# A change to a kernel

A Trainium2 kernel in raw Bass. Each change is traced through the code before it is run; then its result is given, and at the end why.

## The inputs

From the reference program:

~~~python
D_MODEL = 1024
BATCH = 1
SEQ = 512
DEPTH = 1
MEM_LEN = 256
CONV_W = 512
CONV_WIDTH = 3
ATT_HEADS = 8
ATT_DH = 64
ATT_W = ATT_HEADS * ATT_DH
MOBA_BLOCK = 256
MOBA_TOPK = 3
Q_CHUNK = 16
MEM_HEADS = 4
MEM_DH = 128
MEM_W = MEM_HEADS * MEM_DH
NUM_BUCKETS = 32
MAX_EXACT = NUM_BUCKETS // 2
MAX_DISTANCE = 1024
D_FF = 2816
FFN_CONV_WIDTH = 3
N_BRANCHES = 3
RMS_EPS = 1e-6
NEG = -1e30
IN_SPLITS = [CONV_W, CONV_W, CONV_W, ATT_W, ATT_W, ATT_W, MEM_W, D_MODEL, D_MODEL, D_MODEL]
IN_COLS = sum(IN_SPLITS)
IN_OFFSETS = list(np.cumsum(IN_SPLITS)[:-1])
SSD_EXPAND = 2
SSD_D_INNER = SSD_EXPAND * D_MODEL
SSD_HEAD_DIM = 64
SSD_N_HEADS = SSD_D_INNER // SSD_HEAD_DIM
SSD_N_GROUPS = 4
SSD_D_STATE = 128
SSD_CONV = 4
SSD_CHUNK = 128
SSD_CONV_DIM = SSD_D_INNER + 2 * SSD_N_GROUPS * SSD_D_STATE
ATT_HEAD_DIM = 64
ATT_N_HEADS = D_MODEL // ATT_HEAD_DIM
ATT_N_KV = 4
ATT_WINDOW = 128
ATT_BLOCK = 128
ATT_SCALE = ATT_HEAD_DIM ** -0.5
ROPE_THETA = 500000.0
MOE_TOP_K = 2
def setup_inputs(seed=0):
    out = dict(first_inputs(seed))
    for name, value in second_inputs(seed + 1).items():
        if name != "x":
            out[name + "_2"] = value
    return out
def setup_inputs(seed=0):
    import zlib
    import numpy as np
    out = dict(_drawn_inputs(seed))
    spreads = {}
    factors = {'g_mem': 5.799,
     'b_gate': 8.0,
     'ffn_conv_b': 5.062,
     'norm1_g_2': 5.168,
     'conv_b_2': 4.745,
     'ssd_norm_g_2': 6.269,
     'q_norm_g_2': 8.0,
     'k_norm_g_2': 8.0,
     'sinks_2': 64.0,
     'norm2_g_2': 4.455,
     'b_router_group_2': 8.0,
     'b_router_expert_2': 8.0,
     'd_skip_2': 32.673}
    for name, (base, spread) in spreads.items():
        noise = np.random.default_rng([zlib.crc32(name.encode()), seed]).standard_normal(out[name].shape)
        drawn = base * np.exp(spread * noise) if base else spread * noise
        out[name] = __import__('jax').numpy.asarray(drawn.astype(out[name].dtype))
    for name, factor in factors.items():
        out[name] = (out[name] * factor).astype(out[name].dtype)
    return out
~~~

## The kernel

This version passes the check below. Parts that the changes do not touch are left out, as marked.

~~~python
import math
from contextlib import ExitStack
import numpy as np
import concourse.bass as bass
from concourse import mybir
F32 = mybir.dt.float32
F32R = mybir.dt.float32r
BF16 = mybir.dt.bfloat16
I32 = mybir.dt.int32
ACT = mybir.ActivationFunctionType
ALU = mybir.AluOpType
# ... lines 12 to 19 stand in the diff
SLOTS = ["q", "k", "v", "qm", "mk", "mv", "cc", "cv", "cb", "yconv", "ga0", "ga1", "yattn", "gb0", "gb1",
         "ymem", "gc0", "gc1", "out0", "out1"]
# ... lines 22 to 25 left out
COLS = [("g_pre_mix", 8), ("g_mem", 8), ("b_gate", 24), ("conv_mix", 12), ("g_pre_ffn", 8), ("ffn_w", 132),
        ("ffn_b", 44), ("norm1_g", 8), ("conv_w", 96), ("conv_b", 24), ("norm2_g", 8)]
# ... lines 28 to 34 stand in the diff
        out[n] = (at, w)
        at += w
# ... lines 37 to 42 left out
        self.name, self.half, self.kind = name, half, kind
        self.place, self.slot, self.free = None, None, ()
# ... lines 45 to 47 left out
        self.place, self.free = None, ()
def names(kind, *slots):
    return [Chunk(n, h, kind) for n in slots for h in range(2)]
def weight_plan(WRo, Fo):
# ... lines 52 to 68 left out
    def read_by(p):
        name, j = p.key
        if name[0] == "y":
            return "acc", ("y", name[1:], 2 * j + 1)
        if name in ("v", "mv", "q0", "q1", "kv"):
            return ("acc", (name, 1 if name == "mv" else 3)) if j == 3 else ("w_read", p.key)
        if name[:3] == "out":
            return ("acc", ("out", 3, int(name[3]))) if j == 3 else ("w_read", p.key)
        if name[:2] == "oo":
            return ("acc", ("oo", 3, int(name[2]))) if j == 1 else ("w_read", p.key)
        if name[:4] == "down":
            return ("acc", ("dn", 3, 1)) if 4 * int(name[4]) + j >= 18 else ("w_read", p.key)
        if name[0] == "z":
            return "acc", ("zt", int(name[1]), 3)
        return "acc", p.key
# ... lines 84 to 106 left out
        c.slot, c.place = i % 2, WRo + 2048 * (i % 2)
        c.free = emptied(early[i - 2]) if i > 1 else ()
# ... lines 109 to 112 left out
        c.place = WRo + 2048 * c.slot
# ... lines 114 to 117 left out
    ps = [p for p in parts if id(p.chunk) in firsts]
    for i, p in enumerate(ps):
        p.place = WRo + 4096 + 2048 * (i % 4)
        p.free = (read_by(ps[i - 4]),) if i > 3 else ()
# ... lines 122 to 124 left out
        p.place = WRo + 8192 + 2048 * (i % 2)
        p.free = (read_by(xs[i - 2] if i > 1 else ps[i - 4]),)
    zs = [p for c in second for p in c.parts if p.key[0][0] == "z"]
    for i, p in enumerate(zs):
        p.place = WRo + (12288 if i % 2 else 4096)
        p.free = (read_by(zs[i - 2]),) if i > 1 else (("acc", ("y", "mem", 7)) if i else ("acc", ("cm", 3)),)
    for i, p in enumerate(thirds):
        p.place = WRo + 4096 + 2048 * (i % 4)
        p.free = (read_by(thirds[i - 4] if i > 3 else zs[-1] if i < 2 else xs[i - 4]),)
    gates = [p for c in fourth for p in c.parts if p.key[0][0] == "g"]
    for i, p in enumerate(gates):
        p.place = WRo + 6144 + 2048 * (i % 3)
# ... lines 137 to 144 stand in the diff
        self.make, self.sems, self.value, self.made = make, {}, {}, False
        self.n = {}
# ... lines 147 to 150 left out
    def tick(self, name, key=0, by=1):
        self.n[name] = self.n.get(name, 0) + by
        if self.made:
            assert self.value[name, key] == self.n[name], (name, key)
            return self.sem(name), by
        assert (name, key) not in self.value, (name, key)
        self.value[name, key] = self.n[name]
        return None, by
    def at(self, name, key=0):
        return (self.sem(name), self.value[name, key]) if self.made else (name, 0)
# ... lines 161 to 166 left out
    def wait_ge(self, sem, value):
        if self.seen.get(id(sem), 0) < value:
            self.seen[id(sem)] = value
            self.i.wait_ge(sem, value)
# ... lines 171 to 195 left out
def two_layers(nc, dram, out):
    ctx = ExitStack()
    with ctx:
        def sem(name):
            return ctx.enter_context(nc.semaphore("s_" + name))
        ev = Events(sem)
        at, tick = ev.at, ev.tick
# ... lines 203 to 208 left out
        Xo, HTo, MGo, GBo = alloc(4096), alloc(4096), alloc(4096), alloc(1024)
        WRo = alloc(16384)
        Fo = alloc(0)
# ... lines 212 to 215 left out
        for o, n in dict.fromkeys(spots):
            with nc.sbuf_tensor(f"pad_{o}_{n}", [128, o], F32) if o else ExitStack():
                with nc.sbuf_tensor(f"rf_{o}_{n}", [128, n], F32R) as RF[o, n]:
                    pass
        AR = ctx.enter_context(nc.sbuf_tensor("AR", [128, 52752], F32))
        BT16 = ctx.enter_context(nc.sbuf_tensor("BT16", [128, 512], BF16))
        IA = ctx.enter_context(nc.sbuf_tensor("IA", [128, 176], I32))
        PS = ctx.enter_context(nc.psum_tensor("PS", [128, 8, 512], F32))
        banks = Banks(8)
        def area(off, n):
            return AR[:, off:off + n]
# ... lines 227 to 230 left out
        def cut(ap, a):
            return ap.rearrange("p (a b) -> p a b", a=a)
        def ps(key):
            return PS[:, banks.of.get(key, 0), :]
        CP, CC, RR, WS = area(CPo, NCOL), area(CCo, NCS), area(RRo, NROW), area(WSo, 832)
        X, MG, GB = cut(area(Xo, 4096), 4), cut(area(MGo, 4096), 8), area(GBo, 1024)
# ... lines 237 to 239 left out
        def col(key, n):
            if key not in stats:
                stats[key] = stat_at[0]
                stat_at[0] += n
                assert stat_at[0] <= 560
            return AR[:, STo + stats[key]:STo + stats[key] + n]
# ... lines 246 to 248 left out
        def cc(name):
            return CC[:, CS[name][0]:CS[name][0] + CS[name][1]]
# ... lines 251 to 257 left out
        ident, half = cc("ident"), cc("half")
# ... lines 259 to 317 left out
        GT2 = SNG
# ... lines 319 to 330 stand in the diff
        f += 288
# ... lines 332 to 336 left out
        CNT, NB, CA, CB2 = (area(f + 64 * i, 64) for i in range(4))
# ... lines 338 to 350 stand in the diff
                self.name, self.src, self.n, self.g, self.hi, self.lo, self.xn = name, src, n, g, hi, lo, xn
            def ss(self, i):
                return col(("norm", self.name), self.n)[:, i:i + 1]
        N1 = Norm("n1", X, 4, "g_pre_mix", HH, HL, XN)
# ... lines 355 to 369 left out
        def tensor(e):
# ... lines 371 to 520 left out
                    tile(f"{gate}{k // 4}", k % 4, N1, ("a_out", ("gate", 8 * bi + k)))
# ... lines 522 to 534 left out
                    tile("cc", j, N1, ("v_out" if j % 2 else "a_out", ("cc", j)))
# ... lines 536 to 544 left out
                tile(name, j, N3, ("v_out", ("cs", tix, 3)))
# ... lines 546 to 554 left out
                    tile(name, j, N1, ("v_out" if j % 2 else "a_out", (name, j)))
# ... lines 556 to 558 left out
                    tile(name, j, N, ("v_out" if j % 2 else "a_out", (name, j)), n)
# ... lines 560 to 568 left out
                    tile(f"up{s}", j, N2, ("v_out", ("uc", s, j, 2)))
# ... lines 570 to 703 left out
                    tile(f"gs{k // 4}", k % 4, N3, ("a_out", ("gate2", k)))
# ... lines 705 to 772 left out
            for k in range(8):
                tile(f"gt{k // 4}", k % 4, N3, ("a_out", ("gate2", 8 + k)))
# ... lines 775 to 777 left out
                w = cut(raw(f"ao{k // 4}", k % 4 // 2)[:, 1024 * (k % 2):1024 * (k % 2) + 1024], 8)
                plain(("ao", k), w, 8, 0, OT, ("v_out", ("gm2", 8 + k)))
            rows_out("oo", ("oo0", "oo1"), 8, G2, "gl2")
            for k in range(8):
                b, was = banks.take(("hr", k), ("a_out" if k % 2 else "v_out", ("hr", k)))
# ... lines 783 to 789 stand in the diff
            e.wait_ge(*at("wsmall"))
# ... lines 791 to 803 left out
                               start=u == 0, stop=u == i)
# ... lines 805 to 834 stand in the diff
                for q in range(2):
                    m = e.i.transpose(PS[:, b, 128 * q:128 * q + 128], hs[:, 128 * q:128 * q + 128], ident)
                m.then_inc(*tick("acc", ("ht", blk)))
                b2 = []
                for hf in range(2):
                    b, was = banks.take(("ye", blk, hf), ("a_out" if hf else "v_out", ("ye", blk, hf)))
# ... lines 841 to 856 stand in the diff
                e.wait_ge(*at("w_hi", p.key))
                src = area(p.chunk.place + p.off, p.width)
                e.i.tensor_tensor(rounded(p.place + p.width, p.width), src, rounded(p.place, p.width).bitcast(F32), ALU.subtract).then_inc(
# ... lines 860 to 881 left out
                        e.i.tensor_copy(dst[:, j, 0:n], ps((name, j))[:, 0:n]).then_inc(*tick("v_out", (name, j)))
# ... lines 883 to 904 left out
                        e.i.tensor_scalar(Pi, Pi, rs[:, i:i + 1], None, ALU.mult).then_inc(*tick("v_out", ("p1", h, i)))
# ... lines 906 to 926 left out
                        e.i.tensor_scalar(nq, nq, 128.0 ** -0.5, None, ALU.mult).then_inc(*tick("v_out", ("mm", h, q)))
# ... lines 928 to 987 left out
                    e.i.tensor_scalar(AT[:, j, :], CCB[:, j, :], c[2], None, ALU.mult).then_inc(*tick("v_out", ("a2", j)))
# ... lines 989 to 1016 left out
                    e.i.tensor_tensor(X[:, i, :], X[:, i, :], o, ALU.add).then_inc(*tick("v_out", (st, "x", i)))
# ... lines 1018 to 1075 left out
                        e.i.tensor_tensor(y, YB[:, (4 * s + j - 2) % 8, :], y, ALU.mult).then_inc(*tick("v_out", ("fm", k)))
                        e.wait_ge(*at("a_out", ("fh", k)))
                        e.i.tensor_tensor(FL[k], y, FH[k].bitcast(F32), ALU.subtract).then_inc(*tick("v_out", ("fl", k)))
# ... lines 1079 to 1086 left out
                e.i.tensor_tensor(WDL, WD, WDH.bitcast(F32), ALU.subtract).then_inc(*tick("v_out", "wdl"))
# ... lines 1088 to 1099 left out
            e.i.tensor_scalar(DT, DT, 0.0, None, ALU.max).then_inc(*tick("v_out", "dmx"))
            e.wait_ge(*at("v_out", "dmx"))
            e.i.tensor_tensor(DT, DT, DA, ALU.add).then_inc(*tick("v_out", "dt"))
            na = col("na", 32)
            e.wait_ge(*at("a_out", "na"))
            e.i.tensor_scalar(na, na, -1.0, None, ALU.mult).then_inc(*tick("v_out", "na"))
# ... lines 1106 to 1124 left out
                e.i.tensor_tensor(t1, t1, ZB[:, c % 2, :], ALU.mult).then_inc(*tick("v_out", ("fz", g, c)))
# ... lines 1126 to 1199 left out
                            e.i.tensor_copy(PV, ps(("st", g, 0))).then_inc(*tick("v_out", ("pv", g, 0)))
                        else:
                            e.wait_ge(*at("a_out", "cde"))
                            e.i.tensor_tensor(h8(PV), h8(PV), b4(CDE, c, g), ALU.mult).then_inc(*tick("v_out", ("pd", g, c)))
                            e.wait_ge(*at("v_out", ("pd", g, c)))
                            e.i.tensor_tensor(PV, PV, ps(("st", g, c)), ALU.add).then_inc(*tick("v_out", ("pv", g, c)))
# ... lines 1206 to 1215 left out
                    e.i.tensor_tensor(t1, t1, T2, ALU.add).then_inc(*tick("v_out", ("t1", g, c)))
# ... lines 1217 to 1229 left out
            e.i.tensor_copy(pf, IA[:, 0:4]).then_inc(*tick("v_out", "pf"))
# ... lines 1231 to 1235 left out
            e.i.tensor_scalar(R2, R1, 1.0 / (2 * math.pi), 12582912.0, ALU.mult, ALU.add).then_inc(*tick("v_out", "r2"))
            e.wait_ge(*at("v_out", "r2"))
            e.i.tensor_scalar(R2, R2, 12582912.0, None, ALU.subtract).then_inc(*tick("v_out", "r3"))
# ... lines 1239 to 1246 left out
            e.i.tensor_scalar(R1, R1, math.pi - 1e-6, -math.pi + 1e-6, ALU.min, ALU.max).then_inc(*tick("v_out", "ang"))
            e.wait_ge(*at("a_out", "cos"))
            e.i.tensor_tensor(COS, COS, COS, ALU.mult).then_inc(*tick("v_out", "c2"))
            e.wait_ge(*at("v_out", "c2"))
            e.i.tensor_scalar(COS, COS, -2.0, 1.0, ALU.mult, ALU.add).then_inc(*tick("v_out", "cos"))
# ... lines 1252 to 1266 left out
                    e.i.tensor_tensor(MG[:, k, :], GT2[:, k % 2, :], ps(("so", k)), ALU.mult).then_inc(
                        *tick("v_out", ("gm2", k)))
# ... lines 1269 to 1294 left out
                    e.i.tensor_tensor(va, q2, si, ALU.mult).then_inc(*tick("v_out", ("ra", i)))
                    e.i.tensor_tensor(vb, q1, si, ALU.mult).then_inc(*tick("v_out", ("rb", i)))
                    e.i.tensor_tensor(vc, q2, ci, ALU.mult).then_inc(*tick("v_out", ("rc", i)))
                    e.wait_ge(*at("v_out", ("rb", i)))
                    e.i.tensor_tensor(q1, q1, ci, ALU.mult).then_inc(*tick("v_out", ("rd", i)))
                    e.wait_ge(*at("v_out", ("rd", i)))
                    e.i.tensor_tensor(q1, q1, va, ALU.subtract).then_inc(*tick("v_out", ("re", i)))
                    e.i.tensor_tensor(q2, vb, vc, ALU.add).then_inc(*tick("v_out", ("qr", i)))
# ... lines 1303 to 1324 left out
                    e.i.tensor_reduce(nm[:, 0:1], L[:, 0:128], AX, ALU.max).then_inc(*tick("v_out", ("ma", pos)))
                    e.i.tensor_reduce(nm[:, 1:4], m3(L[:, 128:896]), AX, ALU.max).then_inc(*tick("v_out", ("mb", pos)))
# ... lines 1327 to 1330 left out
                    e.i.tensor_tensor(rs, rs, nm, ALU.add).then_inc(*tick("v_out", ("rt", pos)))
# ... lines 1332 to 1334 left out
                    e.i.tensor_scalar(L[:, 0:128], L[:, 0:128], rs[:, 0:1], None, ALU.mult).then_inc(*tick("v_out", ("pa", pos)))
# ... lines 1336 to 1345 left out
            for k in range(8):
# ... lines 1347 to 1351 left out
                e.wait_ge(*at("acc", ("ao", k)))
                e.i.tensor_tensor(GT2[:, g, :], GT2[:, g, :], ps(("ao", k)), ALU.mult).then_inc(*tick("v_out", ("gm2", n)))
                e.wait_ge(*at("v_out", ("gm2", n)))
                e.i.tensor_tensor(MG[:, k, :], MG[:, k, :], GT2[:, g, :], ALU.add).then_inc(*tick("v_out", ("ga2", n)))
                e.wait_ge(*at("a_out", ("gh2", k)))
                e.i.tensor_tensor(G2[1][k], MG[:, k, :], G2[0][k].bitcast(F32), ALU.subtract).then_inc(*tick("v_out", ("gl2", k)))
            for u in range(4):
                lows.upto(e, min(PART["oo0", 0] + u + 2, len(parts)))
# ... lines 1360 to 1366 stand in the diff
                    xi = X[:, i, 512 * h:512 * h + 512]
                    e.wait_ge(*at("acc", ("oo", i, h)))
# ... lines 1369 to 1373 left out
            e.i.tensor_copy(BT16[:, 0:128], cc("stri")).then_inc(*tick("v_out", "b16a"))
            e.i.tensor_copy(BT16[:, 128:256], cc("ones")).then_inc(*tick("v_out", "b16b"))
            for k in (0, 2, 4, 6):
                e.wait_ge(*at("acc", ("hr", k)))
                e.i.tensor_copy(HR[:, k, :], ps(("hr", k))).then_inc(*tick("v_out", ("hr", k)))
# ... lines 1379 to 1398 left out
            first("og", OG, GL, gm, cc("rev8"), 8)
# ... lines 1400 to 1405 stand in the diff
            m.then_inc(*tick("v_out", "el"))
# ... lines 1407 to 1409 left out
            first("o1st", O1, EL, v1, cc("rev64"), 64)
# ... lines 1411 to 1431 left out
            e.i.tensor_scalar(CNT, ps("rank")[:, 256:320], -float(CAP), 0.0, ALU.add, ALU.max).then_inc(*tick("v_out", "cnt"))
# ... lines 1433 to 1443 left out
            for q in range(6):
                st = 1 << q
                e.wait_ge(*at("v_out", f"sum{q}"))
                e.i.tensor_copy(b_[:, 0:st], a_[:, 0:st])
                e.i.tensor_tensor(b_[:, st:64], a_[:, st:64], a_[:, 0:64 - st], ALU.add).then_inc(*tick("v_out", f"sum{q + 1}"))
                a_, b_ = b_, a_
            incl = a_
            e.wait_ge(*at("v_out", "sum6"))
            e.i.tensor_tensor(NB, incl, NB, ALU.subtract).then_inc(*tick("v_out", "nbx"))
            e.wait_ge(*at("v_out", "nbx"))
            e.i.tensor_scalar(NB, NB, 128.0, float(NST - CAP), ALU.mult, ALU.add).then_inc(*tick("v_out", "nb"))
            e.i.tensor_tensor(S1, EL, row(cc("e32"), 64), ALU.add).then_inc(*tick("v_out", "s1a"))
# ... lines 1456 to 1459 left out
            e.i.tensor_scalar(EL, EL, CAP - 0.5, None, ALU.is_lt).then_inc(*tick("v_out", "fits"))
# ... lines 1461 to 1466 left out
            for j, oh in enumerate((O1, O2)):
# ... lines 1468 to 1470 left out
                e.wait_ge(*at("v_out", f"sp{j}"))
# ... lines 1472 to 1505 stand in the diff
        def vector_end(e):
            v1, v2 = col("v1", 4), col("v2", 4)
# ... lines 1508 to 1515 left out
        def scalar(e):
            def one_hi(e, n):
# ... lines 1518 to 1522 left out
                e.i.activation(rounded(p.place, p.width), area(p.chunk.place + p.off, p.width), ACT.Copy).then_inc(
# ... lines 1524 to 1527 left out
            def squared(N, i):
                e.i.activation(N.xn[:, i, :], N.src[:, i, :], ACT.Square, accum_out=N.ss(i)).then_inc(
# ... lines 1530 to 1612 left out
            def norm_add(st, N, free):
                def squares(i):
                    o, ss = N.xn[:, i, :], col((st, "ss", i), 4)
                    for h in range(2):
                        e.wait_ge(*at("acc", (st, i, h)))
                        e.wait_ge(*at(*free))
                        e.i.activation(o[:, 512 * h:512 * h + 512], ps((st, i, h)), ACT.Square,
                                       accum_out=ss[:, h:h + 1]).then_inc(*tick("a_out", (st, "s", i, h)))
# ... lines 1621 to 1803 left out
            def attention_2():
# ... lines 1805 to 1816 left out
                def scores(pos):
# ... lines 1818 to 1820 left out
                    for n in range(4):
                        lo_, hi_ = (0, 128) if n == 0 else (128 + 256 * (n - 1), 128 + 256 * n)
                        e.i.activation(L[:, lo_:hi_], L[:, lo_:hi_], ACT.Exp, bias=nm[:, n:n + 1],
                                       accum_out=rs[:, n:n + 1]).then_inc(*tick("a_out", ("e2", pos, n)))
# ... lines 1825 to 1828 left out
                for pos in range(16):
# ... lines 1830 to 1832 left out
                    for half_ in range(2):
# ... lines 1834 to 1837 left out
                        e.i.activation(PTT[:, s, lo_:lo_ + 128 * n_], ps(("tt2", pos, half_))[:, 0:128 * n_],
                                       ACT.Copy).then_inc(*tick("a_out", ("pt2", pos, half_)))
                    yield
            zipped(dense_2(), attention_2())
            for k in range(8):
# ... lines 1843 to 1847 left out
                e.i.activation(G2[0][k], MG[:, k, :], ACT.Copy).then_inc(*tick("a_out", ("gh2", k)))
            for u in range(4):
                highs.upto(e, min(PART["oo0", 0] + u + 2, len(parts)))
# ... lines 1851 to 1857 stand in the diff
            for k in (1, 3, 5, 7):
                e.wait_ge(*at("acc", ("hr", k)))
                e.i.activation(HR[:, k, :], ps(("hr", k)), ACT.Copy).then_inc(*tick("a_out", ("hr", k)))
            e.wait_ge(*at("v_out", "vg"))
# ... lines 1862 to 1880 stand in the diff
                e.i.activation(ye[:, 512:1024], ps(("ye", blk, 1)), ACT.Copy).then_inc(*tick("a_out", ("ye", blk, 1)))
        def pool(e):
# ... lines 1883 to 1890 left out
            def reload(src, st):
                for i in range(4):
                    e.i.dma_start(X[:, i, :], src[128 * i:128 * i + 128, :]).then_inc(*tick(f"x{i}", st, 16))
            def norm_add(st, N, store):
                def sums(i):
                    ss = col((st, "ss", i), 4)
                    for h in range(2):
                        e.wait_ge(*at("a_out", (st, "s", i, h)))
                    e.i.tensor_tensor(ss[:, 2:3], ss[:, 0:1], ss[:, 1:2], ALU.add).then_inc(*tick("p_out", (st, "a", i)))
                    e.wait_ge(*at("p_out", (st, "a", i)))
                    rstd((st, i), ss[:, 2:3], 1, 1024).then_inc(*tick("p_out", (st, "r", i)))
                sums(0)
                for i in range(4):
# ... lines 1904 to 1907 left out
                    e.wait_ge(*at("v_out", (st, "x", i)))
                    e.i.dma_start(store[128 * i:128 * i + 128, :], X[:, i, :]).then_inc(*tick(f"st{i}", st, 16))
                    norm(N, i)
            for i in range(2):
                e.i.dma_start(MEMR[:, i, :], dram["mem"][128 * i:128 * i + 128, :]).then_inc(*tick(f"mem{i}", 0, 16))
# ... lines 1913 to 1964 left out
            e.i.dma_start(MKo, dram["mask2"]).then_inc(*tick("mask2", 0, 16))
            e.i.dma_start(IA[:, 0:4], dram["pos"]).then_inc(*tick("pos", 0, 16))
            for i in range(4):
                e.wait_ge(*at("v_out", ("qs", i)))
                rstd(("q", i), col(("qs", i), 20), 20, 64).then_inc(*tick("p_out", ("qr", i)))
            for pos in range(16):
                L, rs = m3(LB[:, pos % 2, 128:896]), col(("rs2", pos), 4)
                e.wait_ge(*at("v_out", ("rc2", pos)))
                e.i.tensor_tensor(L, L, rs[:, 1:4].unsqueeze(2).to_broadcast([128, 3, 256]), ALU.mult).then_inc(
                    *tick("p_out", ("pb", pos)))
            e.wait_ge(*at("acc", ("ao", 7)))
            reload(dram["x2d"], "oo")
            e.wait_ge(*at("v_out", ("ga2", 15)))
            e.i.dma_start(GB, dram["gains"][2:3, :].to_broadcast([128, 1024])).then_inc(*tick("gains", 2, 16))
            for i in range(4):
# ... lines 1980 to 1986 stand in the diff
            e.i.dma_start(IA[:, 96:104], dram["tokid"]).then_inc(*tick("tokid", 0, 16))
# ... lines 1988 to 1990 left out
            for j in range(2):
                for i in range(4):
                    u = 4 * j + i
                    e.i.indirect_dma_start(dram["tab"], bass.IndirectOffsetOnAxis(ap=IA[:, 8 + u:9 + u], axis=0),
                                           IA[:, 96 + u:97 + u], None, bounds_check=NSLOT - 1, oob_is_err=False).then_inc(
# ... lines 1996 to 1998 left out
            e.i.dma_start(IA[:, 16:63], dram["tab"].rearrange("(b p) o -> p (b o)", p=128)).then_inc(*tick("tab_in", 0, 16))
            def gather(blk):
                s = blk % 2
                if blk > 1:
                    e.wait_ge(*at("acc", ("xt", blk - 2, 1)))
                e.i.indirect_dma_start(XB[:, s, :], None, dram["h2d"],
                                       bass.IndirectOffsetOnAxis(ap=IA[:, 128 + blk:129 + blk], axis=0), bounds_check=511,
                                       oob_is_err=False).then_inc(*tick(f"gather{s}", blk, 16))
            for i in range(4):
# ... lines 2008 to 2016 stand in the diff
                e.i.indirect_dma_start(dram["ya"], bass.IndirectOffsetOnAxis(ap=IA[:, 16 + blk:17 + blk], axis=0),
                                       YE[:, s, :], None, bounds_check=1023, oob_is_err=False).then_inc(
# ... lines 2019 to 2026 stand in the diff
            def one_in(e, n):
                c = chunks[n]
                for was in c.free:
                    e.wait_ge(*at(*was))
                e.i.dma_start(area(c.place, 2048), dram["wpack"][SLOT[c.name], :, 2048 * c.half:2048 * c.half + 2048]).then_inc(
# ... lines 2032 to 2036 left out
            for i in range(4):
                e.i.dma_start(X[:, i, :], dram["x"][128 * i:128 * i + 128, :]).then_inc(*tick(f"xin{i}", 0, 16))
            until("down4", 3)
            e.wait_ge(*at("acc", ("n3", 7)))
# ... lines 2041 to 2055 stand in the diff
                e.wait_ge(*at("v_out", ("z1", i)))
                e.i.dma_start(out[128 * i:128 * i + 128, :], X[:, i, :]).then_inc(*tick(f"out{i}", 0, 16))
            for i in range(4):
                e.wait_ge(*at(f"out{i}"))
        xb, xt, hs, hd, ye = XB[:, 0, :], cut(XT[:, 0, :], 8), HS[:, 0, :], cut(HD[:, 0, :], 2), YE[:, 0, :]
        gw, dw = area(GUs[0], 4096), area(DNs[0], 2048)
# ... lines 2062 to 2068 stand in the diff
                for k in range(4):
                    m = e.transpose(PS[:, hf, 128 * k:128 * k + 128],
                                    xb[:, 512 * hf + 128 * k:512 * hf + 128 * k + 128], ident)
                m.then_inc(lpe, 1)
            e.wait_ge(lve, i * 6 + 3)
# ... lines 2074 to 2078 left out
            e.wait_ge(lve, i * 6 + 4)
# ... lines 2080 to 2082 left out
            e.wait_ge(lve, i * 6 + 5)
            e.wait_ge(ldn, i * 16 + 16)
            for hf in range(2):
                for q in range(2):
                    m = e.matmul(PS[:, 4 + hf, :], hd[:, q, :], cut(dw, 2)[:, q, 512 * hf:512 * hf + 512], start=q == 0,
# ... lines 2088 to 2095 stand in the diff
            e.tensor_tensor(hs, hs, PS[:, 2, 256:512], ALU.mult).then_inc(lve, 1)
            e.wait_ge(lpe, i * 6 + 4)
            e.tensor_copy(hd, cut(PS[:, 3, 0:256], 2)).then_inc(lve, 1)
            e.wait_ge(lpe, i * 6 + 6)
            e.tensor_copy(ye[:, 0:512], PS[:, 4, :]).then_inc(lve, 1)
            for s, n in ((lpe, 6), (lve, 6), (lac, 3), (lga, 16), (lsc, 16), (lgu, 16), (ldn, 16)):
                e.wait_ge(s, i * n + n)
        def scalar_more(e, i):
            e.wait_ge(lpe, i * 6 + 2)
            e.activation(xt[:, 4:8, :], cut(PS[:, 1, :], 4), ACT.Copy).then_inc(lac, 1)
            e.wait_ge(lpe, i * 6 + 3)
            e.activation(hs, PS[:, 2, 0:256], ACT.Silu).then_inc(lac, 1)
            e.wait_ge(lpe, i * 6 + 6)
            e.activation(ye[:, 512:1024], PS[:, 5, :], ACT.Copy).then_inc(lac, 1)
        def pool_more(e, i):
            e.wait_ge(lve, i * 6 + 2)
# ... lines 2112 to 2114 left out
            e.wait_ge(lve, i * 6 + 6)
# ... lines 2116 to 2123 left out
        def sync_more(e, i):
            for w, lo, width, s in ((gw, 0, 4096, lgu), (dw, 4096, 2048, ldn)):
                x = e.value_load(IA[0:1, bass.ds(i + 64, 1)], min_val=0, max_val=63)
                e.dma_start(w, wexp[bass.ds(x, 1), :, lo:lo + width].rearrange("a p c -> (a p) c")).then_inc(s, 16)
            e.wait_ge(lpe, i * 6 + 6)
            e.sem_inc(rest_s, 1)
        def overflow(e, more, waits):
            e.wait_ge(*at("v_out", "be"))
            e.wait_ge(*at("v_out", "tok"))
            if not ev.made:
                return
            n = e.i.value_load(IA[0:1, 95:96], min_val=0, max_val=NOV)
            with e.i.If(n > 0):
                for w in waits:
                    e.i.wait_ge(*at(*w))
                with e.i.Fori(0, n) as i:
                    more(e.i, i)
# ... lines 2141 to 2143 left out
        def all_vector(e):
            vector(e)
            overflow(e, vector_more, done)
            vector_end(e)
        def all_scalar(e):
            scalar(e)
# ... lines 2150 to 2156 stand in the diff
            overflow(e, sync_more, done)
            sync_end(e)
# ... lines 2159 to 2178 left out
def constants():
# ... lines 2180 to 2182 left out
    def put(name, v):
        o, w = CS[name]
        c[:, o:o + w] = v
    put("ident", np.eye(128, dtype=f))
    put("triu", (i[:, None] <= i[None, :]).astype(f))
    put("stri", (i[:, None] < i[None, :]).astype(f))
    put("ones", 1.0)
# ... lines 2190 to 2196 stand in the diff
    nf = np.maximum(n, 16).astype(f)
    large = 16 + (np.log(nf / f(16)) / f(math.log(1024 / 16)) * f(16)).astype(np.int32)
    bucket = np.where(n < 16, n, np.minimum(large, 31))
    onehot = (bucket[None, :] == np.arange(32)[:, None]).astype(f)
# ... lines 2201 to 2206 left out
def kernel(**inputs):
# ... lines 2208 to 2220 left out
    def put(name, a):
        pack[SLOT[name], :, 0:a.shape[1]] = a
# ... lines 2223 to 2285 left out
    ins, dram = {}, {}
    for name, a in arrays.items():
        a = _np.ascontiguousarray(a)
        ins[f"in_{name}"] = a
        dram[name] = nc.dram_tensor(f"in_{name}", a.shape, _mybir.dt.from_np(a.dtype), kind="ExternalInput").ap()
    for name, shape, dt in (("bvec", [8, 128, 640], F32), ("h2d", [512, 1024], F32),
                            ("x1d", [512, 1024], F32), ("x2d", [512, 1024], F32), ("tab", [NSLOT, 1], I32),
                            ("ya", [1024, 1024], F32)):
        dram[name] = nc.dram_tensor(name, shape, dt, kind="Internal").ap()
# ... lines 2295 to 2299 left out
~~~

## The check

Each version is built for the chip and then run in the instruction-level simulator with its race detector on. The run must end, and the outputs must be finite and agree with the reference within bounds. A version can fail by a data race, a semaphore race, a deadlock, NaN or inf, wrong values, a read of memory that it has not written, or a refusal by the build. The simulator fills memory that was never written with NaN and refuses most reads of bytes that still belong to an earlier tile. The race detector takes semaphore waits and drains, with what follows from them, as order. Queue order serves between TensorE's matmuls and transposes, except in the row-tile case below; on another engine it does not order a compute instruction's write after an earlier compute instruction's read, whatever the distance. It also counts as data races, when nothing orders them, two engines on one PSUM bank and 32-partition quadrant, reads included; two matmuls from different row tiles of one tiling mode into one bank and quadrant; and two Pool instructions in which different Q7 cores both read or both write the same 16 partitions, the cores being counted from each operand's start partition. A wait on an engine's compute instruction covers its earlier compute instructions. Most reads of SBUF or PSUM bytes last written under another tensor's name are refused, padding included.

## Change 1, to the kernel above

~~~diff
--- before.py
+++ after.py
@@ -12,8 +12,8 @@
 AX = mybir.AxisListType.X
 NEG = -1e30
 EPS = 1e-6
-CAP = 32
-NOV = 31
+CAP = 64
+NOV = 15
 NST = 64 * CAP
 NSLOT = NST + NOV * 128
 HEADS2 = [4 * (2 * kp + par) + i for kp in range(2) for i in range(4) for par in range(2)]
@@ -28,7 +28,7 @@
 ROWS = [("dt_bias", 32), ("a_log", 32), ("d_skip", 32), ("q_g", 64), ("k_g", 64), ("sinks", 16),
         ("b_r", 72)]
 CST = [("ident", 128), ("triu", 128), ("stri", 128), ("ones", 128), ("e32", 64), ("rev64", 64), ("rev8", 8),
-       ("iob", 31), ("invf", 8), ("half", 64)]
+       ("iob", NOV), ("invf", 8), ("half", 64)]
 def offsets(parts):
     at, out = 0, {}
     for n, w in parts:
@@ -137,8 +137,8 @@
         p.free = (read_by(gates[i - 3] if i > 2 else thirds[9 + i]),)
     oos = [p for c in fourth for p in c.parts if p.key[0][0] == "o"]
     for i, p in enumerate(oos):
-        p.place = Fo + 12032 + 4096 * (i % 2)
-        p.free = (read_by(oos[i - 2]) if i > 1 else ("acc", ("so", 7)),)
+        p.place = Fo - 4096 if i % 2 else Fo + 12032
+        p.free = (read_by(oos[i - 2]) if i > 1 else ("acc", ("ao" if i else "so", 7)),)
     return chunks, parts, order, {(c.name, c.half): i for i, c in enumerate(chunks)}
 class Events:
     def __init__(self, make):
@@ -319,12 +319,13 @@
         m3 = lambda ap: ap.rearrange("p (n k) -> p n k", k=256)
         G2 = ([rounded(Fo + 1024 + 512 * k, 512) for k in range(8)],
               [rounded(Fo + 5120 + 512 * k, 512) for k in range(8)])
-        XR, HR = cut(area(HTo, 4096), 4), MG
+        HR = MG
         GUs = [WRo + 4096 * k for k in range(5)] + [HTo]
         DNs = [WRo + 20480 + 2048 * k for k in range(6)]
         XB = cut(area(MGo, 2048), 2)
         XT = cut(area(MGo + 2048, 2048), 2)
         f = WRo + 32768
+        XR = [area(f + 768 + 1024 * i, 1024) for i in range(3)] + [GB]
         HS, HD, YE = cut(area(f, 512), 2), cut(area(f + 512, 512), 2), cut(area(f + 1024, 2048), 2)
         WR72 = cut(WS[:, 256:832], 8)
         RL = cut(area(f, 288), 4)
@@ -338,13 +339,13 @@
         f += 256
         S1, S2 = (area(f + 256 * i, 256).rearrange("p (i g) -> p i g", i=4) for i in range(2))
         V16 = BT16[:, 256:512].rearrange("p (i g) -> p i g", i=4)
-        BEF = area(HTo, 31 * 64).rearrange("p (b e) -> p b e", b=31)
+        BEF = area(GBo, NOV * 64).rearrange("p (b e) -> p b e", b=NOV)
         YC = [AR[:, o:o + 2048].rearrange("p (j d) -> p j d", j=2) for o in GUs[0:4]]
         YA2 = dram["ya"].rearrange("(t j) d -> t j d", j=2)
+        NBLK = 64 * CAP // 128
         bc = lambda ap, n: ap.unsqueeze(2).to_broadcast([128, 4, n])
         row = lambda ap, n: ap.unsqueeze(1).to_broadcast([128, 4, n])
         el4 = lambda ap: ap.rearrange("p i (g e) -> p i g e", g=8)
-        N_PRE = 5
         wexp = dram["wexp"]
         class Norm:
             def __init__(self, name, src, n, g, hi, lo, xn):
@@ -783,7 +784,7 @@
                 e.wait_ge(*at(*was))
                 for i in range(4):
                     e.wait_ge(*at("v_out", ("h2", i)))
-                    m = e.i.transpose(PS[:, b, 128 * i:128 * i + 128], XR[:, i, 128 * k:128 * k + 128], ident)
+                    m = e.i.transpose(PS[:, b, 128 * i:128 * i + 128], XR[i][:, 128 * k:128 * k + 128], ident)
                 m.then_inc(*tick("acc", ("hr", k)))
             b, was = banks.take("rl", ("v_out", "rl"))
             e.wait_ge(*at(*was))
@@ -805,30 +806,34 @@
             for u in range(4):
                 m = e.i.matmul(PS[:, b, 256:320], BT16[:, 128:256], V16[:, u, :], start=u == 0, stop=u == 3)
             m.then_inc(*tick("acc", "rank"))
-            for blk in range(16):
+            def turned_rows(blk):
                 s = blk % 2
-                xb, xt, hs, hd = XB[:, s, :], cut(XT[:, s, :], 8), HS[:, s, :], cut(HD[:, s, :], 2)
                 e.wait_ge(*at(f"gather{s}", blk))
                 for hf in range(2):
                     b, was = banks.take(("xt", blk, hf), ("a_out" if hf else "v_out", ("xt", blk, hf)))
                     e.wait_ge(*at(*was))
                     for k in range(4):
                         m = e.i.transpose(PS[:, b, 128 * k:128 * k + 128],
-                                          xb[:, 512 * hf + 128 * k:512 * hf + 128 * k + 128], ident)
+                                          XB[:, s, 512 * hf + 128 * k:512 * hf + 128 * k + 128], ident)
                     m.then_inc(*tick("acc", ("xt", blk, hf)))
+            turned_rows(0)
+            for blk in range(NBLK):
+                s = blk % 2
+                xt, hs, hd = cut(XT[:, s, :], 8), HS[:, s, :], cut(HD[:, s, :], 2)
                 b, was = banks.take(("gu", blk), ("v_out", ("hm", blk)))
                 e.wait_ge(*at(*was))
                 e.wait_ge(*at("v_out", ("xt", blk, 0)))
                 e.wait_ge(*at("a_out", ("xt", blk, 1)))
-                for pair in range(2):
-                    for k in range(8):
-                        for j in (2 * pair, 2 * pair + 1):
-                            n = 4 * blk + j
-                            e.wait_ge(*at(f"gu{n % 6}", n))
-                            w = cut(area(GUs[n % 6], 4096), 8)
-                            m = e.i.matmul(PS[CAP * j:CAP * j + CAP, b, :], xt[:, k, CAP * j:CAP * j + CAP], w[:, k, :],
-                                           start=k == 0, stop=k == 7)
-                    m.then_inc(*tick("acc", ("gu", blk, pair)))
+                for k in range(8):
+                    for j in range(2):
+                        n = 2 * blk + j
+                        e.wait_ge(*at(f"gu{n % 6}", n))
+                        w = cut(area(GUs[n % 6], 4096), 8)
+                        m = e.i.matmul(PS[CAP * j:CAP * j + CAP, b, :], xt[:, k, CAP * j:CAP * j + CAP], w[:, k, :],
+                                       start=k == 0, stop=k == 7)
+                m.then_inc(*tick("acc", ("gu", blk)))
+                if blk + 1 < NBLK:
+                    turned_rows(blk + 1)
                 b, was = banks.take(("ht", blk), ("v_out", ("hd", blk)))
                 e.wait_ge(*at(*was))
                 e.wait_ge(*at("v_out", ("hm", blk)))
@@ -841,16 +846,15 @@
                     e.wait_ge(*at(*was))
                     b2.append(b)
                 e.wait_ge(*at("v_out", ("hd", blk)))
-                for pair in range(2):
-                    for hf in range(2):
-                        for q in range(2):
-                            for j in (2 * pair, 2 * pair + 1):
-                                n = 4 * blk + j
-                                e.wait_ge(*at(f"dn{n % 6}", n))
-                                w = cut(area(DNs[n % 6], 2048), 2)
-                                m = e.i.matmul(PS[CAP * j:CAP * j + CAP, b2[hf], :], hd[:, q, CAP * j:CAP * j + CAP],
-                                               w[:, q, 512 * hf:512 * hf + 512], start=q == 0, stop=q == 1)
-                    m.then_inc(*tick("acc", ("dn2", blk, pair)))
+                for hf in range(2):
+                    for q in range(2):
+                        for j in range(2):
+                            n = 2 * blk + j
+                            e.wait_ge(*at(f"dn{n % 6}", n))
+                            w = cut(area(DNs[n % 6], 2048), 2)
+                            m = e.i.matmul(PS[CAP * j:CAP * j + CAP, b2[hf], :], hd[:, q, CAP * j:CAP * j + CAP],
+                                           w[:, q, 512 * hf:512 * hf + 512], start=q == 0, stop=q == 1)
+                    m.then_inc(*tick("acc", ("dn2", blk, hf)))
         def vector(e):
             def one_lo(e, n):
                 p = parts[n]
@@ -1360,7 +1364,7 @@
             def row_3(i):
                 e.wait_ge(*at("p_out", ("r3", i)))
                 e.wait_ge(*at("gains", 2))
-                e.i.scalar_tensor_tensor(out=XR[:, i, :], in0=X[:, i, :], scalar=col("ss3", 4)[:, i:i + 1], in1=GB,
+                e.i.scalar_tensor_tensor(out=XR[i], in0=X[:, i, :], scalar=col("ss3", 4)[:, i:i + 1], in1=GB,
                                          op0=ALU.mult, op1=ALU.mult).then_inc(*tick("v_out", ("h2", i)))
             for i in range(4):
                 for h in range(2):
@@ -1400,6 +1404,8 @@
             e.wait_ge(*at("v_out", "og"))
             e.i.tensor_scalar(VG, OG, -1.0, 1e30, ALU.add, ALU.mult).then_inc(*tick("v_out", "vg2"))
             e.wait_ge(*at("v_out", "vg2"))
+            for i in range(4):
+                e.wait_ge(*at(f"st{i}", "h2"))
             for i in range(4):
                 m = e.i.tensor_tensor(el4(EL)[:, i], RL[:, i, 8:72].rearrange("p (g e) -> p g e", g=8),
                                       VG[:, i, :].unsqueeze(2).to_broadcast([128, 8, 8]), ALU.add)
@@ -1472,34 +1478,35 @@
                 e.i.tensor_reduce(sl[:, 4 * j:4 * j + 4], S2, AX, ALU.add).then_inc(*tick("v_out", f"sl{j}"))
             e.wait_ge(*at("v_out", "sl1"))
             e.i.tensor_copy(IA[:, 8:16], sl).then_inc(*tick("v_out", "slot"))
-            bef = col("bef", 31)
-            for i in range(4):
-                e.wait_ge(*at(f"st{i}", "h2"))
-            e.i.tensor_tensor(BEF, incl.unsqueeze(1).to_broadcast([128, 31, 64]),
-                              cc("iob").unsqueeze(2).to_broadcast([128, 31, 64]), ALU.is_le).then_inc(*tick("v_out", "bef0"))
+            bef = col("bef", NOV)
+            e.i.tensor_tensor(BEF, incl.unsqueeze(1).to_broadcast([128, NOV, 64]),
+                              cc("iob").unsqueeze(2).to_broadcast([128, NOV, 64]), ALU.is_le).then_inc(*tick("v_out", "bef0"))
             e.wait_ge(*at("v_out", "bef0"))
             e.i.tensor_reduce(bef, BEF, AX, ALU.add).then_inc(*tick("v_out", "bef1"))
             e.wait_ge(*at("v_out", "bef1"))
             e.i.tensor_scalar(bef, bef, 63.0, None, ALU.min).then_inc(*tick("v_out", "bef2"))
             e.wait_ge(*at("v_out", "bef2"))
-            e.i.tensor_copy(IA[:, 64:95], bef).then_inc(*tick("v_out", "be0"))
+            e.i.tensor_copy(IA[:, 64:64 + NOV], bef).then_inc(*tick("v_out", "be0"))
             e.i.tensor_copy(IA[:, 95:96], incl[:, 63:64]).then_inc(*tick("v_out", "be"))
             e.wait_ge(*at("tab_in"))
-            e.i.tensor_scalar(IA[:, 128:175], IA[:, 16:63], 1, None, ALU.logical_shift_right).then_inc(*tick("v_out", "tok0"))
-            e.wait_ge(*at("v_out", "tok0"))
-            e.i.tensor_scalar(IA[:, 128:175], IA[:, 128:175], 511.0, None, ALU.min).then_inc(*tick("v_out", "tok"))
-            for blk in range(16):
-                s = blk % 2
-                xt, hs, hd, ye = cut(XT[:, s, :], 8), HS[:, s, :], cut(HD[:, s, :], 2), YE[:, s, :]
+            e.i.tensor_scalar(IA[:, 128:175], IA[:, 16:63], 1, None, ALU.logical_shift_right).then_inc(*tick("v_out", "tok"))
+            def turned_rows(blk):
+                xt = cut(XT[:, blk % 2, :], 8)
                 e.wait_ge(*at("acc", ("xt", blk, 0)))
                 if blk > 1:
-                    e.wait_ge(*at("acc", ("gu", blk - 2, 1)))
+                    e.wait_ge(*at("acc", ("gu", blk - 2)))
                 e.i.tensor_copy(xt[:, 0:4, :], cut(ps(("xt", blk, 0)), 4)).then_inc(*tick("v_out", ("xt", blk, 0)))
+            turned_rows(0)
+            for blk in range(NBLK):
+                s = blk % 2
+                hs, hd, ye = HS[:, s, :], cut(HD[:, s, :], 2), YE[:, s, :]
                 e.wait_ge(*at("a_out", ("hs", blk)))
                 e.i.tensor_tensor(hs, hs, ps(("gu", blk))[:, 256:512], ALU.mult).then_inc(*tick("v_out", ("hm", blk)))
+                if blk + 1 < NBLK:
+                    turned_rows(blk + 1)
                 e.wait_ge(*at("acc", ("ht", blk)))
                 e.i.tensor_copy(hd, cut(ps(("ht", blk))[:, 0:256], 2)).then_inc(*tick("v_out", ("hd", blk)))
-                e.wait_ge(*at("acc", ("dn2", blk, 1)))
+                e.wait_ge(*at("acc", ("dn2", blk, 0)))
                 if blk > 1:
                     e.wait_ge(*at(f"scatter{s}", blk - 2))
                 e.i.tensor_copy(ye[:, 0:512], ps(("ye", blk, 0))).then_inc(*tick("v_out", ("ye", blk, 0)))
@@ -1851,7 +1858,7 @@
             def row_3(i):
                 e.wait_ge(*at("v_out", ("oo", "m", i, 1)))
                 e.wait_ge(*at("acc", ("ao", 7)))
-                e.i.activation(XR[:, i, :], X[:, i, :], ACT.Square, accum_out=col("ss3", 4)[:, i:i + 1]).then_inc(
+                e.i.activation(area(MGo + 1024 * i, 1024), X[:, i, :], ACT.Square, accum_out=col("ss3", 4)[:, i:i + 1]).then_inc(
                     *tick("a_out", ("s3", i)))
             for i in range(4):
                 row_3(i)
@@ -1862,19 +1869,23 @@
             e.i.activation(VG, VG, ACT.Exp).then_inc(*tick("a_out", "vge"))
             e.wait_ge(*at("v_out", "v2d"))
             e.i.activation(col("v2", 4), col("v2", 4), ACT.Exp).then_inc(*tick("a_out", "v2e"))
-            for blk in range(16):
+            def turned_rows(blk):
+                xt = cut(XT[:, blk % 2, :], 8)
+                e.wait_ge(*at("acc", ("xt", blk, 1)))
+                if blk > 1:
+                    e.wait_ge(*at("acc", ("gu", blk - 2)))
+                e.i.activation(xt[:, 4:8, :], cut(ps(("xt", blk, 1)), 4), ACT.Copy).then_inc(*tick("a_out", ("xt", blk, 1)))
+            e.wait_ge(*at("v_out", "tok"))
+            turned_rows(0)
+            for blk in range(NBLK):
                 s = blk % 2
-                xt, hs, ye = cut(XT[:, s, :], 8), HS[:, s, :], YE[:, s, :]
-                e.wait_ge(*at("acc", ("xt", blk, 1)))
-                if blk == 0:
-                    e.wait_ge(*at("v_out", "tok"))
-                if blk > 1:
-                    e.wait_ge(*at("acc", ("gu", blk - 2, 1)))
-                e.i.activation(xt[:, 4:8, :], cut(ps(("xt", blk, 1)), 4), ACT.Copy).then_inc(*tick("a_out", ("xt", blk, 1)))
-                e.wait_ge(*at("acc", ("gu", blk, 1)))
+                hs, ye = HS[:, s, :], YE[:, s, :]
+                e.wait_ge(*at("acc", ("gu", blk)))
                 if blk > 1:
                     e.wait_ge(*at("acc", ("ht", blk - 2)))
                 e.i.activation(hs, ps(("gu", blk))[:, 0:256], ACT.Silu).then_inc(*tick("a_out", ("hs", blk)))
+                if blk + 1 < NBLK:
+                    turned_rows(blk + 1)
                 e.wait_ge(*at("acc", ("dn2", blk, 1)))
                 if blk > 1:
                     e.wait_ge(*at(f"scatter{s}", blk - 2))
@@ -1980,7 +1991,7 @@
                 e.wait_ge(*at("a_out", ("s3", i)))
                 rstd(("r3", i), col("ss3", 4)[:, i:i + 1], 1, 1024).then_inc(*tick("p_out", ("r3", i)))
                 e.wait_ge(*at("v_out", ("h2", i)))
-                e.i.dma_start(dram["h2d"][128 * i:128 * i + 128, :], XR[:, i, :]).then_inc(*tick(f"st{i}", "h2", 16))
+                e.i.dma_start(dram["h2d"][128 * i:128 * i + 128, :], XR[i]).then_inc(*tick(f"st{i}", "h2", 16))
             e.i.memset(IA[:, 16:63], 4096).then_inc(*tick("p_out", "empty"))
             e.wait_ge(*at("p_out", "empty"))
             e.i.dma_start(dram["tab"].rearrange("(p c) o -> p (c o)", p=128), IA[:, 16:63]).then_inc(*tick("tab_out", 0, 16))
@@ -2008,9 +2019,9 @@
                 e.wait_ge(*at(f"st{i}", "h2"))
             e.wait_ge(*at("v_out", "tok"))
             gather(0)
-            for blk in range(16):
+            for blk in range(NBLK):
                 s = blk % 2
-                if blk < 15:
+                if blk + 1 < NBLK:
                     gather(blk + 1)
                 e.wait_ge(*at("v_out", ("ye", blk, 0)))
                 e.wait_ge(*at("a_out", ("ye", blk, 1)))
@@ -2019,8 +2030,8 @@
                     *tick(f"scatter{s}", blk, 16))
         def pool_end(e):
             for s in range(2):
-                e.wait_ge(*at(f"scatter{s}", 14 + s))
-            e.wait_ge(*at("acc", ("dn2", 15, 1)))
+                e.wait_ge(*at(f"scatter{s}", NBLK - 2 + s))
+            e.wait_ge(*at("acc", ("dn2", NBLK - 1, 1)))
             for i in range(4):
                 e.i.dma_start(YC[i], YA2[128 * i:128 * i + 128]).then_inc(*tick(f"x{i}", "yc", 16))
         def sync(e):
@@ -2041,15 +2052,13 @@
             e.i.dma_start(WD, dram["wdt"]).then_inc(*tick("wdt", 0, 16))
             loads.upto(e, len(chunks))
             for n in range(64):
-                if n < N_PRE:
+                if n < 6:
                     e.wait_ge(*at("acc", ("oo", 3, 1)))
-                elif n == 5:
-                    e.wait_ge(*at("gather0", 0))
                 else:
-                    e.wait_ge(*at("acc", ("gu", (n - 6) // 4, (n - 6) % 4 // 2)))
+                    e.wait_ge(*at("acc", ("gu", (n - 6) // 2)))
                 e.i.dma_start(area(GUs[n % 6], 4096), wexp[n, :, 0:4096]).then_inc(*tick(f"gu{n % 6}", n, 16))
                 if n > 5:
-                    e.wait_ge(*at("acc", ("dn2", (n - 6) // 4, (n - 6) % 4 // 2)))
+                    e.wait_ge(*at("acc", ("dn2", (n - 6) // 2, 1)))
                 e.i.dma_start(area(DNs[n % 6], 2048), wexp[n, :, 4096:6144]).then_inc(*tick(f"dn{n % 6}", n, 16))
         def sync_end(e):
             for i in range(4):
@@ -2062,7 +2071,7 @@
         lpe, lve, lac = sem("loop_acc"), sem("loop_v_out"), sem("loop_a_out")
         lga, lsc, lgu, ldn = sem("loop_gather"), sem("loop_scatter"), sem("loop_gu"), sem("loop_dn")
         rest_p, rest_s = sem("rest_pool"), sem("rest_sync")
-        done = (("acc", ("dn2", 15, 1)), ("v_out", ("ye", 15, 0)), ("a_out", ("ye", 15, 1)))
+        done = (("acc", ("dn2", NBLK - 1, 1)), ("v_out", ("ye", NBLK - 1, 0)), ("a_out", ("ye", NBLK - 1, 1)))
         def tensor_more(e, i):
             e.wait_ge(lga, i * 16 + 16)
             for hf in range(2):
@@ -2088,8 +2097,8 @@
                                  stop=q == 1)
                 m.then_inc(lpe, 1)
         def vector_more(e, i):
-            e.tensor_copy(IA[:, 112:113], IA[:, bass.ds(i + 32, 1)]).then_inc(lve, 1)
-            e.tensor_copy(IA[:, 113:114], IA[:, bass.ds(i + 144, 1)]).then_inc(lve, 1)
+            e.tensor_copy(IA[:, 112:113], IA[:, bass.ds(i + 16 + NBLK, 1)]).then_inc(lve, 1)
+            e.tensor_copy(IA[:, 113:114], IA[:, bass.ds(i + 128 + NBLK, 1)]).then_inc(lve, 1)
             e.wait_ge(lpe, i * 6 + 1)
             e.tensor_copy(xt[:, 0:4, :], cut(PS[:, 0, :], 4)).then_inc(lve, 1)
             e.wait_ge(lac, i * 3 + 2)
@@ -2150,7 +2159,7 @@
             overflow(e, scalar_more, done)
         def all_pool(e):
             pool(e)
-            overflow(e, pool_more, done + (("scatter0", 14), ("scatter1", 15)))
+            overflow(e, pool_more, done + (("scatter0", NBLK - 2), ("scatter1", NBLK - 1)))
             pool_end(e)
         def all_sync(e):
             sync(e)
@@ -2190,7 +2199,7 @@
     put("e32", (CAP * np.arange(64)).astype(f)[None])
     put("rev64", (64 - np.arange(64)).astype(f)[None])
     put("rev8", (8 - np.arange(8)).astype(f)[None])
-    put("iob", np.arange(31).astype(f)[None])
+    put("iob", np.arange(NOV).astype(f)[None])
     put("invf", (f(500000.0) ** (-np.arange(0, 16, 2, dtype=f) / f(16))).astype(f)[None])
     put("half", -0.5)
     n = 511 - np.arange(512)
~~~

### Trace

1. Hunks in order.
- CAP 32→64, NOV 31→15; "iob" gets NOV columns.
- Odd `oos` parts move from Fo+16128 to Fo-4096, with new first free event ("acc", ("ao", 7)).
- `XR` becomes three areas at f+768, f+1792, f+2816, plus `GB`. BEF moves from HTo to GBo. NBLK appears and N_PRE goes.
- TensorE: XR indexing, `turned_rows` run ahead, two experts per block, one "gu" event per block, "dn2" keyed by hf.
- VectorE: XR[i]; st waits moved before EL; BEF of NOV; the clamp to 511 removed; run-ahead copies.
- ScalarE: Square output goes to MGo+1024*i; run-ahead copies.
- Pool: XR[i] store, NBLK loops. Sync: six preloads, halved indices.
- Overflow loop: offsets 16+NBLK and 128+NBLK, done events, "iob" data.

2. Do the slot sizes agree? NST = 64*64 = 4096 and NSLOT = 4096+15*128 = 6016 = 47*128, so `IA[:, 16:63]` still fits 47 columns. NBLK = 32 and 32+15 = 47. Overflow columns are 48..62 and 160..174, inside 16:63 and 128:175. An overflowing expert needs at least 65 of 1024 assignments, so at most 15 blocks arise. BEF takes 960 of GB's 1024 columns. "iob" shrinks later offsets by 16 words, or 64 bytes, so element alignment stays.

3. Odd `oos`: a part holds hi at place and lo at place+width, so the old pair ended at Fo+20224 and the new odd one covers WRo+12288..16384. Printed `zs` use that place earlier, and gates and thirds end at WRo+12288. Could a conversion wait for ao 7 too early and lock? The printed conversion `highs.upto(e, min(PART["oo0", 0] + u + 2, len(parts)))` follows the gh2 loop, and ga2 on VectorE waits for `("ao", k)`. TensorE emits all ao before rows_out "oo", so ao 7 does not depend on that conversion. Part 3 waits for part 1's read. Earlier look-ahead calls and the list `spots` are left out.

4. Square into MG: who still reads MG? ScalarE's own gh2 reads it, and ScalarE queue order would not cover write after read. The Square waits for `("oo", "m", i, 1)` on VectorE, which follows gl2, and gl2 waits for `("a_out", ("gh2", k))`. That chain orders both readers. HR later rewrites MG: hr waits on h2, h2 on r3, r3 on s3. Ordered as well.

5. XR[3] is GB, so row 3 writes in place over a gain row that rows 0..2 read on the same engine. Queue order does not suffice there. Row 3 waits for `("p_out", ("r3", 3))`; Pool, before that rstd, executed `e.wait_ge(*at("v_out", ("h2", i)))` for i=2. So r3 3 implies h2 0..2 finished. The in-place access has identical output and in1 positions.

6. XR[0..2] cover Fo+17152..20224, the old odd `oos` ground, now vacated. Even `oos` end at Fo+16128, G2 at Fo+9216. They are written as AR and read as AR by transposes and the DMA, so the name matches. Routing temporaries lie at f+288 onward. EL, O1, O2, S1 and the like come after the moved `e.wait_ge(*at(f"st{i}", "h2"))`. TensorE reads of XR are covered by the rl result, which comes after hr 7. GL, OG and VG are written before the st waits; their addresses are in left-out lines, and nothing printed puts them above f+768.

7. BEF over GB: the DMA of XR[3] ended by the same st wait, the transposes by rl. The moved waits cover what the removed ones did. The st DMAs need only h2, so no cycle arises.

8. Does HTo free early enough? GUs[5]=HTo formerly waited for gather0. XR and BEF left it, and n=5 now waits for oo 3 1, later on TensorE than every ao. DNs[5] at WRo+30720..32768 meets even `oos`, read before oo 3 1, and ends at f. GUs[3] covers the new odd part, also released by oo 3 1.

9. Removed clamp: empty slots hold 4096, shifted to 2048. The gather has `bounds_check=511, oob_is_err=False`, so those rows are left alone. Would XB then hold NaN? XB is the first half of MG, fully written by the HR copies, k=0..3. Stale rows are finite, each row stays independent through both products, and the scatter's bound 1023 rejects index 4096. The overflow gather's own bounds argument is left out.

10. Loop waits. TensorE emits xt0, gu0, xt1, ht0, dn2 0, gu1, xt2, and so on. XT slot for blk+1 waits `("gu", blk - 1)` by the blk-2 rule. XB: gather(2) waits xt 0. HS waits ht blk-2. HD for blk overwrites what dn2(blk-2,1) reads, while VectorE now waits only for hf 0. Is hf 1 covered? VectorE first waits ht(blk), emitted after dn2(blk-2,1), and a wait covers earlier instructions. Yes.

11. Banks: if `take` rotates over eight, from s: xt0=s,s+1; gu0=s+2; xt1=s+3,4; ht0=s+5; ye0=s+6,7; gu1 takes s, released by xt(0,0); xt2 takes s+1 and s+2, released by xt(0,1) and hm 0; gu2 takes ye(0,0)'s bank. Each release precedes on its engine anything that needs the new taker. The body of `Banks` is left out. VectorE reads ye half 0 while hf 1 fills another bank, so no collision by the Trainium skill's PSUM rule.

12. Cycle test: at blk=1, gather(2) follows Pool's ye 0 waits and scatter 0; ye 0 needs dn2 0, already emitted before gu1. VectorE goes hm1, xt2, hd1, ye1; ScalarE goes hs1, xt2, ye1. TensorE goes gu1, xt2, ht1, dn2 1. All agree. At blk=31 each engine skips the run-ahead and Pool skips gather(32).

13. Matmuls: outputs at partitions 0:64 and 64:128 take separate quadrants, so start at k=0 for j=1 leaves j=0's bits alone under the Trainium skill's zero region. Start partitions 0 and 64 are legal, and K is the full 128, one row tile. The 512 columns fill one bank.

14. Weight slots: n=6 waits gu 0, which read n=0 and 1; n=63 waits gu 28, which read 56 and 57. dn n waits `("dn2", (n - 6) // 2, 1)`, the last hf. Blocks 0..2 use preloads 0..5, so no lock.

15. ScalarE's first hs over RL follows tok, which is after every routing read. YE over XR follows the st waits: ScalarE's half through dn2, hd and VectorE. The end waits name scatter 30 and 31 and dn2 31, all ticked.

16. No printed fault is found. The riskiest access is row 3 writing GB over its own gains; `e.wait_ge(*at("p_out", ("r3", i)))` with Pool's prior h2 wait closes it. The residual risk is in left-out layout: GL, OG and VG against XR[0], the users of WRo+12288, and the overflow gather's bound. The forecast is a pass.

Verdict before the run: it passes the check (chance of passing: 77 in 100).

### Result

The version passed the check. It also gave the right result on a Trainium2 chip.

## Why change 1 passed

A near version failed with a data race:

~~~text
RaceCondition: Single-core race (core 0)
READ(AR) without proper synchronization with prior op WRITE(AR) which is Activation instruction #791, but this READ is only synchronized with Activation instructions through #790.
Prior Instruction I-2929 : ACT Activation wait:S[s_v_out]>=1000 out=[dt.float32@AR_set+15104:[[52752, 128], [1, 1024]], dt.float32@AR_set+2656:[[52752, 128], [1, 1]]] in=[dt.float32@AR_set+5888:[[52752, 128], [1, 1024]], 0, 1, 0] func=ActivationFunctionType.Square  update:S[s_a_out]++1
[cut]
~~~

From that version to this one:

~~~diff
--- before.py
+++ after.py
@@ -1859,5 +1859,5 @@
                 e.wait_ge(*at("v_out", ("oo", "m", i, 1)))
                 e.wait_ge(*at("acc", ("ao", 7)))
-                e.i.activation(XR[i], X[:, i, :], ACT.Square, accum_out=col("ss3", 4)[:, i:i + 1]).then_inc(
+                e.i.activation(area(MGo + 1024 * i, 1024), X[:, i, :], ACT.Square, accum_out=col("ss3", 4)[:, i:i + 1]).then_inc(
                     *tick("a_out", ("s3", i)))
             for i in range(4):
~~~

The fragile place is `GB`. It holds the gain row that VectorE's `row_3` reads as `in1=GB` for every i, and the change also makes it `XR[3]`.

This version's Square puts its throwaway result at `area(MGo + 1024 * i, 1024)`, so `GB` keeps the gains until row 3's in-place write. Pool's `e.wait_ge(*at("v_out", ("h2", i)))` for i = 2 precedes `("r3", 3)`, so rows 0 to 2 have finished reading by then.

The near version wrote the Square to `XR[i]`. Its message names a Square reading AR+5888 and writing AR+15104. If the printed `alloc` calls are contiguous, X[3] at 5888 puts Xo at 2816 and GBo at 2816+12288 = 15104. That Square is therefore i = 3, writing into `GB`. The READ is not named; likely it is `row_3(2)`, ordered only after `("s3", 2)`, which would be #790.

Ordering alone would not have saved the gains, since row 3 waits for that Square and would then read squares in their place (not run). The check's rule on waits decides the race, and the code decides the overwrite. MG is safe as scratch: its readers finish before `("oo", "m", i, 1)`.

The trace in hindsight. The forecast was right. Steps 4 and 5 decided it: the Square's writes to MG are ordered after the gh2 and gl2 reads, and row 3's overwrite of `GB` comes after `("h2", 2)`. Step 4 did not say what the move to MG prevents, namely a Square over the gains in `GB`; the near run supplies that.

Steps 3, 6 and 9 left open the early conversion calls, the addresses of GL, OG and VG, and the overflow gather's bound. Step 11 assumed that `banks.take` rotates. The pass settles these for the tested input in the simulator; whether the overflow loop ran is not shown. The chip run separately gave the right result.

To carry over. When a buffer that still holds an operand is reused as an output row, check every instruction that names the new alias, including a discarded main output beside an `accum_out`, against each remaining read of the old contents.
